# A change to a kernel

A Trainium2 kernel in Tile. Each change is traced through the code before it is run; then its result is given, and at the end why.

## The inputs

From the reference program:

~~~python
D_MODEL = 1024
BATCH = 1
SEQ = 512
DEPTH = 2
CTX_LEN = 256
GRID_W = 64
SGU_HEADS = 4
SGU_HEAD_DIM = 64
SGU_W = SGU_HEADS * SGU_HEAD_DIM
CHUNK = 128
FNET_GROUPS = 4
FNET_GROUP_DIM = 64
FNET_W = FNET_GROUPS * FNET_GROUP_DIM
MLA_HEADS = 4
QK_NOPE_DIM = 128
QK_ROPE_DIM = 64
QK_DIM = QK_NOPE_DIM + QK_ROPE_DIM
V_DIM = 128
Q_LORA = 256
KV_LORA = 128
MLA_W = MLA_HEADS * V_DIM
Q_BLOCK = 128
ROPE_THETA = 10000.0
OFF_U = 0
OFF_V = OFF_U + SGU_W
OFF_F = OFF_V + SGU_W
OFF_Q = OFF_F + FNET_W
OFF_KV = OFF_Q + Q_LORA
OFF_KR = OFF_KV + KV_LORA
IN_W = OFF_KR + QK_ROPE_DIM
MIX_W = SGU_W + FNET_W + MLA_W
N_EXPERTS = 16
EC_FACTOR = 2
D_EXPERT = 512
EPS = 1e-6
kernel_name = "hybrid_dit_sgu_fnet_mla_ecmoe"
_drawn_inputs = setup_inputs
def setup_inputs(seed: int = 0) -> dict:
    key = jax.random.key(seed)
    ks = jax.random.split(key, 22)
    def nrm(k, shape, scale):
        return jax.random.normal(k, shape, jnp.float32) * scale
    return {
        "x": nrm(ks[0], (BATCH, SEQ, D_MODEL), 1.0),
        "c": nrm(ks[1], (BATCH, D_MODEL), 1.0),
        "ctx": nrm(ks[2], (BATCH, CTX_LEN, D_MODEL), 1.0),
        "c_ctx": nrm(ks[3], (D_MODEL,), 1.0),
        "w_ada": nrm(ks[4], (DEPTH, D_MODEL, 6 * D_MODEL), 0.5 * D_MODEL ** -0.5),
        "b_ada": nrm(ks[5], (DEPTH, 6 * D_MODEL), 0.01),
        "w_in": nrm(ks[6], (DEPTH, D_MODEL, IN_W), D_MODEL ** -0.5),
        "sgu_norm": 1.0 + nrm(ks[7], (DEPTH, SGU_W), 0.01),
        "w_sgu": nrm(ks[8], (DEPTH, SGU_HEADS, CHUNK, CHUNK), CHUNK ** -0.5),
        "b_sgu": 1.0 + nrm(ks[9], (DEPTH, SGU_HEADS, CHUNK), 0.01),
        "q_lora_norm": 1.0 + nrm(ks[10], (DEPTH, Q_LORA), 0.01),
        "w_uq": nrm(ks[11], (DEPTH, Q_LORA, MLA_HEADS * QK_DIM), Q_LORA ** -0.5),
        "kv_lora_norm": 1.0 + nrm(ks[12], (DEPTH, KV_LORA), 0.01),
        "w_ukv": nrm(ks[13], (DEPTH, KV_LORA, MLA_HEADS * (QK_NOPE_DIM + V_DIM)), KV_LORA ** -0.5),
        "q_norm": 1.0 + nrm(ks[14], (DEPTH, QK_DIM), 0.01),
        "k_norm": 1.0 + nrm(ks[15], (DEPTH, QK_DIM), 0.01),
        "w_out": nrm(ks[16], (DEPTH, MIX_W, D_MODEL), MIX_W ** -0.5),
        "w_router": nrm(ks[17], (DEPTH, D_MODEL, N_EXPERTS), D_MODEL ** -0.5),
        "w_gate": nrm(ks[18], (DEPTH, N_EXPERTS, D_MODEL, D_EXPERT), D_MODEL ** -0.5),
        "w_up": nrm(ks[19], (DEPTH, N_EXPERTS, D_MODEL, D_EXPERT), D_MODEL ** -0.5),
        "w_down": nrm(ks[20], (DEPTH, N_EXPERTS, D_EXPERT, D_MODEL), D_EXPERT ** -0.5),
    }
def setup_inputs(seed=0):
    import zlib
    import numpy as np
    out = dict(_drawn_inputs(seed))
    spreads = {}
    factors = {'ctx': 4.679,
     'b_ada': 4.495,
     'sgu_norm': 8.0,
     'b_sgu': 8.0,
     'q_lora_norm': 8.0,
     'kv_lora_norm': 8.0,
     'q_norm': 8.0,
     'k_norm': 8.0}
    for name, (base, spread) in spreads.items():
        noise = np.random.default_rng([zlib.crc32(name.encode()), seed]).standard_normal(out[name].shape)
        drawn = base * np.exp(spread * noise) if base else spread * noise
        out[name] = __import__('jax').numpy.asarray(drawn.astype(out[name].dtype))
    for name, factor in factors.items():
        out[name] = (out[name] * factor).astype(out[name].dtype)
    return out
~~~

## The kernel

This version passes the check below. Parts that the changes do not touch are left out, as marked.

~~~python
import math
from contextlib import ExitStack
import numpy as np
import concourse.bass as bass
import concourse.tile as tile
from concourse import mybir
from concourse.masks import make_identity
from concourse._compat import with_exitstack
F32 = mybir.dt.float32
F32R = mybir.dt.float32r
BF16 = mybir.dt.bfloat16
I32 = mybir.dt.int32
U32 = mybir.dt.uint32
AF = mybir.ActivationFunctionType
OP = mybir.AluOpType
AX = mybir.AxisListType
# ... lines 17 to 25 left out
NT2 = 7
FG2 = (3, 7)
FH = 1
PG = lambda l, p, a: p
AW = lambda l, p, a: a
A1 = lambda l, p, a: a if l else p
RP = {"W2": PG, "W3": AW, "four": AW, "Wuq": AW, "Wo": PG}
OV1 = 4
# ... lines 34 to 40 stand in the diff
FK = 2
@with_exitstack
def tile_hybrid_dit(ctx: ExitStack, tc: tile.TileContext, I: dict, out: bass.AP, mark=lambda s: None):
    nc = tc.nc
    D = 1024
    LT, CT = 4, 2
    NE = 16
    act, dve, pool, pe = nc.scalar, nc.vector, nc.gpsimd, nc.tensor
    cst = ctx.enter_context(tc.tile_pool(name="cst", bufs=1))
    pgp = ctx.enter_context(tc.tile_pool(name="pgp", bufs=NPG))
    wk = ctx.enter_context(tc.tile_pool(name="wk", bufs=2))
    st = ctx.enter_context(tc.tile_pool(name="st", bufs=4))
    ps = ctx.enter_context(tc.tile_pool(name="ps", bufs=1, space=PSUM))
    dr = ctx.enter_context(tc.tile_pool(name="dr", bufs=1, space=DRAM))
    uid = [0]
    def nm(s):
        uid[0] += 1
        return f"{s}{uid[0]}"
    def page(dt=F32):
        return pgp.tile([128, PGW], dt, tag="pg", name=nm("pg"), bufs=NPG)
    def awp(dt=F32):
        return pgp.tile([128, PGW], dt, tag="aw", name=nm("aw"), bufs=NAW)
    def psA():
        return ps.tile([128, 1024], F32, tag="A", name=nm("A"), bufs=2)
    def psB():
        return ps.tile([128, 512], F32, tag="B", name=nm("B"), bufs=4)
    def t4(dt=F32):
        return wk.tile([128, 1024], dt, tag="t4", name=nm("t4"), bufs=NT4)
    def t2(dt=F32):
        return wk.tile([128, 512], dt, tag="t2", name=nm("t2"), bufs=NT2)
    def small(w, dt=F32):
        return st.tile([128, w], dt, tag=f"s{w}", name=nm("s"), bufs=2 if w > 32 else 6)
    def ld(o, i):
        return nc.sync.dma_start(o, i)
    def f(ap):
        return ap.bitcast(F32)
    def copy(o, i, **k):
        act.activation(o, i, AF.Copy, **k)
    def sub(eng, lo, full, hi):
        eng.tensor_tensor(lo, full, f(hi), op=OP.subtract)
# ... lines 81 to 88 stand in the diff
        mm(o, a[1], b[0], False, last)
    def rms(o, ss, n):
        pool.tensor_scalar(o, ss, 1.0 / n, EPS, op0=OP.mult, op1=OP.add)
        e = mhalf[:, :o.shape[-1]]
        if len(o.shape) == 3:
            e = mhalf[:, :1].unsqueeze(1).to_broadcast(list(o.shape))
        pool.tensor_tensor(o, o, e, op=OP.pow)
    def sumsq(acc, src):
        j = t2(BF16) if src.shape[-1] <= 512 else wk.tile([128, 1024], BF16, tag="t2", name=nm("t2"), bufs=NT2)
        act.activation(j[:, :src.shape[-1]], src, AF.Square, accum_out=acc)
# ... lines 99 to 108 left out
    dve.tensor_tensor(sel, ident[:, 0:16], ident[:, 32:48], op=OP.add)
    dve.tensor_tensor(sel, sel, ident[:, 64:80], op=OP.add)
    dve.tensor_tensor(sel, sel, ident[:, 96:112], op=OP.add)
    ccol = cst.tile([128, 2, 8], F32, name="ccol")
    ld(ccol[:, 0, :], I["c"].rearrange("o (p j) -> p (o j)", j=8))
    ld(ccol[:, 1, :], I["c_ctx"].rearrange("(p j) -> p j", j=8))
    cT = cst.tile([128, 8, 32], F32, name="cT")
    pool.memset(cT, 0.0)
    act.activation(cT[:, :, 0:2].rearrange("p j s -> p s j"), ccol, AF.Silu)
    cols = {}
    rows = {}
    mod1 = {}
    mod2 = {}
    adps = {}
    def ada_load(l, hf, u, w):
        v = I["w_ada"][l].rearrange("(p j) n -> p j n", j=8)[:, 2 * u:2 * u + 2]
        for c in range(2):
# ... lines 126 to 139 stand in the diff
            mod1[l] = cst.tile([128, 2, 32], F32, tag="mod1", name=f"mod1_{l}", bufs=2)
            mod2[l] = cst.tile([128, 2, 16], F32, tag="mod2", name=f"mod2_{l}", bufs=2)
        m = mod1[l]
        a = t2()
        copy(a[:, 0:256], p[:, 0:256])
        t = psB()
        for x in range(2):
            pe.transpose(t[:, x * 128:(x + 1) * 128], a[:, x * 128:(x + 1) * 128], ident)
        tv = t[:, 0:256].rearrange("p (b c r w) -> p b c r w", b=2, c=2, r=2)
        def part(v, c):
            return v.rearrange("p (c h r b) -> p c h b r", c=2, h=2, r=2)[:, c, hf]
        for s in range(2):
            for c in range(2):
                dve.tensor_tensor(part(m[:, s, 0:16], c), tv[:, :, c, :, s], part(cols[l][:, 7:23], c), op=OP.add)
        dve.tensor_scalar(m[:, :, 8 + 4 * hf:12 + 4 * hf], m[:, :, 8 + 4 * hf:12 + 4 * hf], 1.0, None, op0=OP.add)
    def ada_unit(l, g, j):
        if j == 0:
            adps[l, g] = psB()
        p = adps[l, g]
        w = awp()
        ld(w[:, 0:2048], I["w_ada"][l].rearrange("(p j) n -> p j n", j=8)[:, j, g * 2048:(g + 1) * 2048])
        for q in range(4):
            mm(p[32 * q:32 * q + 32, :], cT[:, j, :], w[:, q * 512:(q + 1) * 512], j == 0, j == 7)
# ... lines 163 to 165 left out
    def ada_finish(l, g):
        p = adps[l, g]
        a = t2()
        copy(a, p)
        m = mod1[l]
        t = psB()
# ... lines 172 to 176 left out
        for s in range(2):
            dve.tensor_tensor(m[:, s, o:o + 8].rearrange("p (j q) -> p q j", j=2), tv[:, :, js[0]:js[1], s], bv,
                              op=OP.add)
        m = mod2[l]
        for kh in range(2):
            t = psB()
            for k in range(4):
                for h in range(2):
                    mm(t[64 * h:64 * h + 64, k * 128:(k + 1) * 128], a[:, 4 * kh + k::8], ident, True, True)
            tv = t.rearrange("p (k j w) -> p k j w", k=4, j=4)
            for h in range(2):
                o = (0 if g == 1 else 8) + 4 * kh
                dst = m[64 * h:64 * h + 64, :, o:o + 4]
                j = (2 if g == 1 else 0) + h
                bv = cols[l][64 * h:64 * h + 64, 55 + 8 * (g - 1) + 4 * kh:59 + 8 * (g - 1) + 4 * kh]
                dve.tensor_tensor(dst.rearrange("p s k -> p k s"), tv[64 * h:64 * h + 64, :, j, 0:2],
                                  bv.unsqueeze(2).to_broadcast([64, 4, 2]), op=OP.add)
        if g == 2:
            dve.tensor_scalar(m[:, :, 8:16], m[:, :, 8:16], 1.0, None, op0=OP.add)
    def gate_b(g, l, which, s):
        for h in range(2):
            p = psB()
            for k in range(4):
                c = 16 + 8 * (which - 1) + 4 * h + k
                pe.transpose(p[:, k * 128:(k + 1) * 128], mod1[l][:, s, c:c + 1].to_broadcast([128, 128]), ident)
# ... lines 202 to 214 left out
    def after(a, b):
        tc.add_manual_dep(a.ins, b.ins.name, mybir.DependencyInfo(mybir.DependencyClass.Sync,
                                                                  mybir.DependencyReason.DATA), reason="order")
# ... lines 218 to 224 left out
    def fill(n):
        for _ in range(min(n, len(queue))):
            mark("+ada")
            queue.pop(0)()
            mark("-ada")
# ... lines 230 to 238 left out
    def load_rows(l, r, kn):
        def src(o, n):
            return bass.AP(tensor=I["rowp"].tensor, offset=I["rowp"].offset + l * 640 + o, ap=[[0, 128], [1, n]])
        ld(r, src(0, 512))
        ld(kn, src(512, 128))
        rows[l] = r
    def load_w(src, c0, n, scale=None, later=None, rp=page):
        K = src.shape[0] // 128
        kk = max(1, 2048 // n)
        W = []
        v = src.rearrange("(k p) n -> p k n", p=128)
        for i, k0 in enumerate(range(0, K, kk)):
            m = min(kk, K - k0)
            raw, hi, lo = rp(), page(F32R), page(F32R)
            rv = raw[:, 0:m * n].rearrange("p (k n) -> p k n", k=m)
            hm = m if later is None else m // 2
            for j in range(0, m, hm):
                ld(rv[:, j:j + hm], v[:, k0 + j:k0 + j + hm, c0:c0 + n])
            def fin(i=i, k0=k0, m=m, hi=hi, lo=lo, raw=raw, rv=rv):
                if scale is not None:
                    for j in range(m):
                        dve.tensor_scalar(rv[:, j], rv[:, j], scale[:, k0 + j:k0 + j + 1], None, op0=OP.mult)
                copy(hi[:, 0:m * n], raw[:, 0:m * n])
                sub(pool if i % 2 else dve, lo[:, 0:m * n], raw[:, 0:m * n], hi[:, 0:m * n])
            def part(j, eng, m=m, hi=hi, lo=lo, raw=raw):
                c = slice(j * n, (j + m // 2) * n)
                copy(hi[:, c], raw[:, c])
                sub(eng, lo[:, c], raw[:, c], hi[:, c])
            if later is None:
                fin()
            else:
                later.append(lambda p=part: p(0, dve))
                later.append(lambda p=part, m=m: p(m // 2, pool))
            for j in range(m):
                W.append((hi[:, j * n:(j + 1) * n], lo[:, j * n:(j + 1) * n]))
        return W
    def proj_k(o, H, L, a, W, k, K):
        mm3(o, (H[k][:, a * 128:(a + 1) * 128], L[k][:, a * 128:(a + 1) * 128]), W[k], k == 0, k == K - 1)
    def proj(o, H, L, a, W, fl=()):
        for k in range(len(W)):
            proj_k(o, H, L, a, W, k, len(W))
            if k in fl:
                fill(1)
    def steps(n, *stages):
        S = len(stages)
        def one(i):
            for z in range(S):
                if 0 <= i - z < n:
                    stages[z](i - z)
        return [lambda i=i: one(i) for i in range(n + S - 1)]
# ... lines 289 to 293 left out
        for _, i, j in todo:
            chains[i][j]()
    def rope(tab, src, a, dst, nh):
# ... lines 297 to 305 left out
        dve.tensor_tensor(dst, src, cs.unsqueeze(1).to_broadcast([128, nh, 64]), op=OP.mult)
        dve.tensor_tensor(dst, dst, b[:, 0:64 * nh].rearrange("p (h e) -> p h e", h=nh), op=OP.add)
    def layer(l):
        last = l == 1
        win = I["w_in"][l]
# ... lines 311 to 314 left out
        def ln1_load(s):
            n = CT if s else LT
            src = (c_d if s else x_d) if l == 0 else (xc_d if s else None)
            pgs = [page()[:, 0:2048].rearrange("p (a d) -> p a d", a=2) for _ in range(n // 2)]
            for a in range(n):
                if src is not None:
                    ld(pgs[a // 2][:, a % 2], src[a * 128:(a + 1) * 128, :])
            return pgs
        def ln1(s, pgs):
            n = CT if s else LT
            ss, r = small(4), small(4)
            for a in range(n):
                xa = xi = pgs[a // 2][:, a % 2]
                if l and s == 0:
                    xi = xres[a // 2][:, a % 2]
                sumsq(ss[:, a:a + 1], xi)
                rms(r[:, a:a + 1], ss[:, a:a + 1], D)
                dve.tensor_scalar(xa, xi, r[:, a:a + 1], None, op0=OP.mult)
        w1f = []
        if l == 0:
            load_cols(0)
            xl = ln1_load(0)
            wa = [ada_load(0, 0, u, page()) for u in range(4)]
            W1 = load_w(win, 768, 448, later=w1f)
            wb = [ada_load(0, 1, u, page()) for u in range(4)]
            xcx = ln1_load(1)
            ln1(0, xl)
            mark("+ada")
            for u in range(4):
                ada_half(0, 0, u, wa[u])
            mark("-ada")
            load_cols(1)
        else:
            W1 = load_w(win, 768, 448)
            xl, xcx = ln1_load(0), ln1_load(1)
            ln1(0, xl)
            ln1(1, xcx)
        mark("ht")
        HS = {}
        raws = {}
        pgl, pgc = page(), page()
        rope_t = pgc[:, 1024:1536].rearrange("p (c a d) -> p c a d", c=2, a=4)
        krs = pgc[:, 1536:1920].rearrange("p (i e) -> p i e", i=6)
        def ht_step(s, pgs, hi, lo, i):
            n = CT if s else LT
            w = n * 128
            g = 4 // n
            m = mod1[l]
            t = psB()
            for z in range(g):
                k = i * g + z
                for a in range(n):
                    pe.transpose(t[:, z * w + a * 128:z * w + (a + 1) * 128],
                                 pgs[a // 2][:, a % 2, k * 128:(k + 1) * 128], ident)
            for z in range(g):
                k = i * g + z
                kk = 2048 // w
                o = (k % kk) * w
                h_, l_ = hi[k // kk][:, o:o + w], lo[k // kk][:, o:o + w]
                src = t[:, z * w:(z + 1) * w]
                act.activation(h_, src, AF.Identity, scale=m[:, s, 8 + k:9 + k], bias=m[:, s, k:k + 1])
                u = t2()
                dve.tensor_scalar(u[:, :w], src, m[:, s, 8 + k:9 + k], m[:, s, k:k + 1], op0=OP.mult, op1=OP.add)
                sub(pool if k % 2 else dve, l_, u[:, :w], h_)
# ... lines 379 to 470 stand in the diff
            i = 2 * j
            act.activation(upv[:, i:i + 2], tv[:, :, 0:256], AF.Gelu_apprx_tanh)
            act.activation(vv, tv[:, :, 256:512], AF.Gelu_apprx_tanh)
            for z in range(2):
                sumsq(sv[:, i + z:i + z + 1], vv[:, z])
            rms(rv[:, i:i + 2], sv[:, i:i + 2], 256)
            for z in range(2):
# ... lines 478 to 483 stand in the diff
        flv = flo[:, 0:1536].rearrange("p (i e) -> p i e", i=6)
        for j in range(npair):
            s, a0 = (0, 2 * j) if j < 2 else (1, 0)
            t = psB()
            for z in range(2):
                proj(t[:, z * 256:(z + 1) * 256], HS[s][0], HS[s][1], a0 + z, W3)
                fill(FG3)
            i = 2 * j
            split(t.rearrange("p (z e) -> p z e", z=2), fhv[:, i:i + 2], flv[:, i:i + 2])
        mark("cT")
        rq, rkv = small(8), small(8)
        cTp = {}
        kvpg = page(F32R)
        for s in (0, 1):
            n = CT if s else LT
            w = n * 128
            q_too = not (last and s)
# ... lines 501 to 503 left out
            for a in range(n):
                i = a + 4 * s
                d = raws[s, a]
                if q_too:
                    dve.tensor_scalar(d[:, 0:256], d[:, 0:256], rq[:, i:i + 1], None, op0=OP.mult)
                dve.tensor_scalar(d[:, 256:384], d[:, 256:384], rkv[:, i:i + 1], None, op0=OP.mult)
            def tpose(ft, hi, lo):
                t = psB()
                for a in range(n):
                    pe.transpose(t[:, a * 128:(a + 1) * 128], raws[s, a][:, ft * 128:(ft + 1) * 128], ident)
                split(t[:, 0:w], hi, lo)
                cTp[s, ft] = (hi, lo)
            if q_too:
                qpg = page(F32R)
# ... lines 518 to 521 left out
        after(dve.tensor_tensor(rows[l][:, 256:384], rows[l][:, 256:384], pgc[:, 1920:2048], op=OP.mult), g1_end)
        raw = krs[:, 0:6]
        pool.tensor_tensor(raw, raw, rows[l][:, 448:512].unsqueeze(1).to_broadcast([128, 6, 64]), op=OP.mult)
        kb = t2()[:, 0:256].rearrange("p (a c z i) -> p a c z i", a=4, c=2, z=2)
        kv5 = krs[:, 0:4].rearrange("p a (c z i) -> p a c z i", c=2, z=2)
        sn5 = rope_t[:, 1].rearrange("p a (c z i) -> p a c z i", c=2, z=2)
        for z in range(2):
            for c in range(2):
                pool.tensor_tensor(kb[:, :, c, z], kv5[:, :, c, 1 - z], sn5[:, :, c, z], op=OP.mult)
        dve.tensor_tensor(krs[:, 0:4], krs[:, 0:4], rope_t[:, 0], op=OP.mult)
        dve.tensor_tensor(kv5, kv5, kb, op=OP.add)
# ... lines 533 to 536 left out
        def ypages(s, k0, k1):
            n = CT if s else LT
            w = n * 128
            per = 1024 // w
            for k in range(k0, k1):
                if (k - k0) % per == 0:
                    p = page(F32R)
                o = ((k - k0) % per) * 2 * w
                yT[s, k] = (p[:, o:o + w], p[:, o + w:o + 2 * w])
        mark("sgu")
        ni = 4 if last else 6
# ... lines 548 to 614 left out
        for s in streams:
            def mk(s=s):
# ... lines 617 to 671 left out
        def q_post(i):
# ... lines 673 to 680 left out
            dst = qr[:, 0:256] if s == 0 else q[:, 512:768]
# ... lines 682 to 783 left out
        def att_p(n):
            s, h, a = units[n]
            t = aS[n]
            W = 256 if s else 768
# ... lines 788 to 865 left out
        WT = {}
# ... lines 867 to 874 left out
        def wout_stages(s):
            n = CT if s else LT
            w = n * 128
            src = c_d if s else x_d
            C = WT[s] = dict(ss=small(8), r=small(4))
            g = g1p[:, s * 1024:(s + 1) * 1024]
            ys = ([yT[s, k][0] for k in range(8)], [yT[s, k][1] for k in range(8)])
            C["aff"] = t2()
            if l == 0 and s == 0:
                for z in range(2):
                    xres[z] = page()[:, 0:2048].rearrange("p (a d) -> p a d", a=2)
                for a in range(LT):
                    ld(xres[a // 2][:, a % 2], src[a * 128:(a + 1) * 128, :])
            if s:
                xc = page()[:, 0:2048].rearrange("p (a d) -> p a d", a=2)
                for a in range(n):
                    ld(xc[:, a], src[a * 128:(a + 1) * 128, :])
            for a in range(n):
                C["x", a] = xc[:, a] if s else xres[a // 2][:, a % 2]
            def w_mm(a, h):
                t = C["t", a, h] = psA()[:, 0:512]
                proj(t, ys[0], ys[1], a, Wo[h])
            def w_add(a, h):
                xt, t = C["x", a], C["t", a, h]
                hs = slice(h * 512, (h + 1) * 512)
                u = t2()
                dve.tensor_tensor(u, t, g[:, hs], op=OP.mult)
                dve.tensor_tensor(xt[:, hs], xt[:, hs], u, op=OP.add)
                act.activation(t2()[:, 0:512], xt[:, hs], AF.Square, scale=1.0 / 32,
                               accum_out=C["ss"][:, 2 * a + h:2 * a + h + 1])
            def w_post(a):
# ... lines 906 to 911 left out
                pool.tensor_scalar(r, ss[:, 0:1], ss[:, 1:2], EPS, op0=OP.add, op1=OP.add)
                pool.tensor_tensor(r, r, mhalf[:, 0:1], op=OP.pow)
                dve.tensor_scalar(u, xt, r, None, op0=OP.mult)
                pool.dma_start(xr_d[s][a * 128:(a + 1) * 128, :], u)
            def w_t(a):
                t = [psB(), psB()]
# ... lines 918 to 921 left out
            def w_r(a):
                hT = C["h", a]
                t = psB()
                for k in range(8):
                    mm(t[32 * (k % 4):32 * (k % 4) + 32, 384:512], wr[:, k, :], hT[:, k * 128:(k + 1) * 128],
                       k < 4, k >= 4)
                lgs = t2()[:, 0:128]
                copy(lgs, t[:, 384:512])
                lg = t[:, 0:16]
                mm(lg, lgs, sel, True, True)
                mx, sm, af = small(1), small(1), small(16)
                dve.reduce_max(mx, lg, axis=AX.X)
                dve.tensor_scalar(mx, mx, -1.0, None, op0=OP.mult)
                act.activation(af, lg, AF.Exp, bias=mx, accum_out=sm)
                dve.reciprocal(sm, sm)
                dve.tensor_scalar(af, af, sm, None, op0=OP.mult)
                pe.transpose(t[0:16, 128:256], af, ident)
# ... lines 939 to 964 stand in the diff
            gc = cst.tile([128, 16], F32, tag=f"gc{s}", name=nm("gc"), bufs=1)
            for o in (0, 16):
                dve.tensor_copy(gc[0:64, o // 2:o // 2 + 8], t[0:64, o:o + 16:2])
                dve.tensor_copy(gc[64:128, o // 2:o // 2 + 8], t[64:128, o + 1:o + 16:2])
            ig = cst.tile([64, 16], I32, tag=f"ig{s}", name=nm("ig"), bufs=1)
            dve.tensor_copy(ig, t[0:64, 16:32])
            sc = ig
            if s:
                sc = cst.tile([64, 16], I32, tag="isc", name=nm("isc"), bufs=1)
                dve.tensor_scalar(sc, t[0:64, 16:32], 2.0, hcol, op0=OP.mult, op1=OP.add)
            R[s] = (gc, ig, sc)
        Wt = {}
        M = {}
        def wpages(names, p, kt):
            kk = kt // 2
            n = 2048 // kk
            for z in range(2):
                for name, i in ((name, i) for name in names for i in range(2)):
                    g = awp() if (kt == 4 and z == 1) else page()
                    wload(g[:, 0:2048], I[name][l, 2 * p + i].rearrange("(p k) n -> p (k n)", k=kt)
# ... lines 985 to 987 left out
        def loads_gu(p):
            if p < 8:
                mark("moe")
                wpages(("w_gate", "w_up"), p, 8)
        def loads_d(p):
            if p < 8:
                mark("moe")
                wpages(("w_down",), p, 4)
        xc2 = xc_d.rearrange("n (h d) -> (n h) d", h=2)
        def prep(s, p):
            ig = R[s][1]
            xg = t4()
            if s == 0:
                for i in range(2):
                    e = 2 * p + i
                    pool.indirect_dma_start(out=xg[64 * i:64 * i + 64], out_offset=None, in_=xr_d[0],
                                            in_offset=bass.IndirectOffsetOnAxis(ap=ig[:, e:e + 1], axis=0))
            else:
                for i in range(4):
                    e = 2 * p + i
                    pool.indirect_dma_start(out=xg[32 * i:32 * i + 32], out_offset=None, in_=xr_d[1],
                                            in_offset=bass.IndirectOffsetOnAxis(ap=ig[0:32, e:e + 1], axis=0))
            M["xg", s, p] = xg
        def prep_t(s, p):
            xg = M["xg", s, p]
            t = [psB(), psB()]
# ... lines 1014 to 1020 left out
        def gu(s, p):
            xs = M["xs", s, p]
            if s == 0:
                t = psA()
                for z, name in enumerate(("w_gate", "w_up")):
                    for k in range(8):
                        for i in range(2):
                            mm(t[64 * i:64 * i + 64, z * 512:(z + 1) * 512],
                               xs[:, k * 128 + 64 * i:k * 128 + 64 * i + 64], Wt[name, p, i, k], k == 0, k == 7)
                hd = t2()
                act.activation(hd, t[:, 0:512], AF.Silu)
                dve.tensor_tensor(hd, hd, t[:, 512:1024], op=OP.mult)
            else:
                t = psB()
                for k in range(8):
                    for q in range(4):
                        i = q % 2
                        b = k * 128 + 64 * (p % 2) + 32 * i
                        mm(t[32 * q:32 * q + 32], xs[:, b:b + 32], Wt["w_up" if q >= 2 else "w_gate", p, i, k],
                           k == 0, k == 7)
                hd = t2()
                act.activation(hd[64:128], t[0:64], AF.Silu)
                dve.tensor_tensor(hd[64:128], hd[64:128], t[64:128], op=OP.mult)
            M["hd", s, p] = hd
        def th_(s, p):
            hd = M["hd", s, p]
            t = psB()
            r = slice(64, 128) if s else slice(0, 128)
            w = 64 if s else 128
            for k in range(4):
                pe.transpose(t[:, k * w:(k + 1) * w], hd[r, k::4], ident[r, r])
            hT = t2()
            copy(hT[:, 0:4 * w], t[:, 0:4 * w])
            M["hT", s, p] = hT
        def dn(s, p):
            hT = M["hT", s, p]
            gc, ig, sc = R[s]
            t = psB() if s else psA()
            if s == 0:
                for k in range(4):
                    for h in range(2):
                        for i in range(2):
                            mm(t[64 * i:64 * i + 64, h * 512:(h + 1) * 512],
                               hT[:, k * 128 + 64 * i:k * 128 + 64 * i + 64],
                               Wt["w_down", p, i, k][:, h * 512:(h + 1) * 512], k == 0, k == 3)
                yh, yl = t4(F32R), t4(F32R)
                for h in range(2):
                    hs = slice(h * 512, (h + 1) * 512)
                    dve.scalar_tensor_tensor(t[:, hs], t[:, hs], gc[:, p:p + 1], gb[:, hs], op0=OP.mult, op1=OP.mult)
                copy(yh, t)
                sub(dve, yl, t, yh)
                oh = t2(F32R)
                dve.tensor_scalar(oh, iota, gc[:, 8 + p:9 + p], None, op0=OP.is_equal)
                M["y", p] = (yh, yl, oh)
                return
            for k in range(4):
                for q in range(4):
                    i, h = q // 2, q % 2
                    mm(t[32 * q:32 * q + 32, 0:512], hT[:, k * 64 + 32 * i:k * 64 + 32 * i + 32],
                       Wt["w_down", p, i, k][:, h * 512:(h + 1) * 512], k == 0, k == 3)
            y = t2()
            dve.scalar_tensor_tensor(y, t[:, 0:512], gc[:, p:p + 1], gh, op0=OP.mult, op1=OP.mult)
            for i in range(2):
                e = 2 * p + i
                pool.indirect_dma_start(out=xc2, out_offset=bass.IndirectOffsetOnAxis(ap=sc[:, e:e + 1], axis=0),
                                        in_=y[64 * i:64 * i + 64], in_offset=None, compute_op=OP.add)
        def scat(p):
            yh, yl, oh = M["y", p]
            for a in range(LT):
                xa = xres[a // 2][:, a % 2]
                for h in range(2):
                    hs = slice(h * 512, (h + 1) * 512)
                    t = psB()
                    o1 = oh[:, a * 128:(a + 1) * 128]
                    mm(t, o1, yh[:, hs], True, False)
                    mm(t, o1, yl[:, hs], False, True)
                    dve.tensor_tensor(xa[:, hs], xa[:, hs], t, op=OP.add)
                if last and p == 7:
                    ld(out_d[a * 128:(a + 1) * 128, :], xa)
        if not last:
            mark("wout1")
            n1, m1, d1, p1, q1, r1 = wout_stages(1)
            mark("wout0")
            n0, m0, d0, p0, q0, r0 = wout_stages(0)
            T = [(m1, d1, a) for a in range(n1)] + [(m0, d0, a) for a in range(n0)]
            skew(len(T), lambda i: T[i][0](T[i][2], 0), lambda i: T[i][1](T[i][2], 0))
            mark("wout1")
            skew(n1, lambda a: m1(a, 1), p1, q1)
            mark("wout0")
            m0(0, 1)
            for a in range(n1):
                r1(a)
            router_a(1)
            router_b(1)
            prep(1, 0)
            loads_gu(0)
            loads_gu(1)
            mark("wout0")
            skew(n0, lambda a: m0(a, 1) if a else None, p0, q0, r0)
# ... lines 1120 to 1125 stand in the diff
            mark("wout0")
            router_b(0)
        else:
            mark("wout0")
            n0, m0, d0, p0, q0, r0 = wout_stages(0)
            skew(n0, lambda a: m0(a, 0), lambda a: d0(a, 0))
            skew(n0, lambda a: m0(a, 1), p0, q0, r0)
            loads_gu(0)
# ... lines 1134 to 1139 stand in the diff
            loads_d(0)
            prep(0, 0)
            prep(0, 1)
            prep_t(0, 0)
            gu(0, 0)
            for p in range(8):
                loads_gu(p + 2)
                loads_d(p + 1)
                if p + 1 < 8:
                    prep_t(0, p + 1)
                if p + 2 < 8:
                    prep(0, p + 2)
                if p + 1 < 8:
                    gu(0, p + 1)
                th_(0, p)
                dn(0, p)
                if p:
                    scat(p - 1)
            scat(7)
        else:
            loads_d(0)
            prep(0, 0)
            prep(0, 1)
            prep_t(0, 0)
            gu(0, 0)
            for p in range(8):
                loads_gu(p + 2)
                loads_d(p + 1)
                if p + 1 < 8:
                    prep_t(0, p + 1)
                if p + 2 < 8:
                    prep(0, p + 2)
                if p % 2 == 0 and p + 2 < 8:
                    prep(1, p + 2)
                if p + 1 < 8:
                    gu(0, p + 1)
                th_(0, p)
                dn(0, p)
                if p % 2 == 1 and p + 1 < 8:
                    prep_t(1, p + 1)
                if p and p + 1 < 8:
                    gu(1, p + 1)
                th_(1, p)
                dn(1, p)
                if p:
                    scat(p - 1)
            scat(7)
    for l in range(2):
        if l:
            for hf in range(2):
                for u in range(4):
                    queue.append(lambda hf=hf, u=u: ada_half(1, hf, u, ada_load(1, hf, u, awp())))
        for g in (1, 2):
            for j in range(8):
# ... lines 1194 to 1196 left out
    mark(f"free {tile.free_sbuf_bytes_per_partition(tc)}")
def _consts():
# ... lines 1199 to 1202 left out
    rope = np.zeros((2, 512, 64), f32)
    for c, pos in enumerate((n // 64, n % 64)):
        ang = (pos.astype(f32)[:, None] * freqs.astype(f32)).astype(f32).astype(np.float64)
        rope[0, :, c * 32:c * 32 + 16] = np.cos(ang)
        rope[0, :, c * 32 + 16:c * 32 + 32] = np.cos(ang)
        rope[1, :, c * 32:c * 32 + 16] = -np.sin(ang)
        rope[1, :, c * 32 + 16:c * 32 + 32] = np.sin(ang)
# ... lines 1210 to 1220 left out
    return {"rope": rope, "dftn": dftn, "dftd": dftd}
def _arrays(inputs):
# ... lines 1223 to 1227 left out
    for l in range(2):
        cp.append(np.concatenate([a["b_sgu"][l].T, a["q_lora_norm"][l].reshape(2, 128).T,
                                  a["kv_lora_norm"][l].reshape(1, 128).T, a["b_ada"][l].reshape(48, 128).T,
                                  a["b_ada"][l, 3072:4096].reshape(128, 8),
                                  a["b_ada"][l, 4096:5120].reshape(128, 8)], axis=1))
    o["colp"] = np.ascontiguousarray(np.stack(cp))
    o["rowp"] = np.ascontiguousarray(np.concatenate([a["sgu_norm"], a["q_norm"], a["k_norm"][:, 128:],
                                                         a["k_norm"][:, :128]], axis=1))
    o.update(_consts())
    return {k: np.ascontiguousarray(v) for k, v in o.items()}
_OUTS = [((1, 512, 1024), "float32")]
def kernel(**inputs):
# ... lines 1240 to 1244 left out
    for name, a in _arrays(inputs).items():
        arrays[f"in_{name}_dram"] = a
        args[name] = nc.dram_tensor(f"in_{name}_dram", a.shape, mybir.dt.from_np(a.dtype), kind="ExternalInput").ap()
    shape, dtype = _OUTS[0]
    o = nc.dram_tensor("out_0_dram", shape, mybir.dt.from_np(np.dtype(dtype)), kind="ExternalOutput").ap()
# ... lines 1250 to 1253 left out
~~~

## The check

Each version is built for the chip and then run in the instruction-level simulator with its race detector on. The run must end, and the outputs must be finite and agree with the reference within bounds. A version can fail by a data race, a semaphore race, a deadlock, NaN or inf, wrong values, a read of memory that it has not written, or a refusal by the build. The simulator fills memory that was never written with NaN and refuses most reads of bytes that still belong to an earlier tile. Tile gives a tile its slot at its first write; tiles of one tag take their slots in the order in which the code first writes them, while other ready work may be reordered; a deadlock over slots is found when the kernel is built.

## Change 1, to the kernel above

~~~diff
--- before.py
+++ after.py
@@ -34,7 +34,7 @@
 OV2 = 0
 XW = 4
 KVS = lambda m, p, r, s, t: (m, p, r, s, t)
-FS = 1
+FS = 2
 FG3 = 1
 FX = 0
 FQ = 1
@@ -81,8 +81,10 @@
     def split(src, hi, lo, eng=None):
         copy(hi, src)
         sub(eng or dve, lo, src, hi)
+    lastmm = [None]
     def mm(o, a, b, first, last):
-        pe.matmul(o, a, b, start=first, stop=last, skip_group_check=True)
+        lastmm[0] = pe.matmul(o, a, b, start=first, stop=last, skip_group_check=True)
+        return lastmm[0]
     def mm3(o, a, b, first, last):
         mm(o, a[0], b[0], first, False)
         mm(o, a[0], b[1], False, False)
@@ -126,14 +128,16 @@
             ld(w[:, 0:2048].rearrange("p (j c n) -> p j c n", j=2, c=2)[:, :, c],
                v[:, :, c * 1024 + hf * 512:c * 1024 + (hf + 1) * 512])
         return w
-    def ada_half(l, hf, u, w):
+    def ada_half(l, hf, u, w, dep=None):
         if u == 0:
             adps[l, 0, hf] = psB()
         p = adps[l, 0, hf]
         for j in range(2):
             for q in range(4):
-                mm(p[32 * q:32 * q + 32, 0:256], cT[:, 2 * u + j, :],
-                   w[:, j * 1024 + q * 256:j * 1024 + (q + 1) * 256], u + j == 0, u + j == 4)
+                x = mm(p[32 * q:32 * q + 32, 0:256], cT[:, 2 * u + j, :],
+                       w[:, j * 1024 + q * 256:j * 1024 + (q + 1) * 256], u + j == 0, u + j == 4)
+                if dep and j + q == 0:
+                    after(x, dep)
         if u < 3:
             return
         if hf == 0:
@@ -379,92 +383,110 @@
                 HS[s][0].append(h_)
                 HS[s][1].append(l_)
         ssq, sskv, sskr = small(8), small(8), small(8)
-        for s in (0, 1):
+        hl, acc, w2f = {}, {}, []
+        def ht(s, i):
+            mark("ht")
+            if s not in HS:
+                n = CT if s else LT
+                HS[s] = ([], [])
+                hl[s] = [page(F32R) for _ in range(n // 2)], [page(F32R) for _ in range(n // 2)]
+            ht_step(s, xcx if s else xl, *hl[s], i)
+        def g1(s, i):
+            mark("ht")
             n = CT if s else LT
-            pgs = xcx if s else xl
-            HS[s] = ([], [])
-            hi = [page(F32R) for _ in range(n // 2)]
-            lo = [page(F32R) for _ in range(n // 2)]
             nq = 0 if (last and s) else 256
-            acc = [psA() for _ in range(n // 2)]
-            g = 4 // n
-            wd = nq + 192
-            def g1(i):
-                for z in range(g):
-                    k = i * g + z
-                    Wk = [None] * k + [tuple(x[:, 256 - nq:448] for x in W1[k])]
-                    for a in range(n):
-                        proj_k(acc[a // 2][:, (a % 2) * 512:(a % 2) * 512 + wd], HS[s][0], HS[s][1], a, Wk, k, 8)
-            if s:
-                W2 = load_w(win, 0, 512, rp=RP["W2"](l, page, awp))
-            else:
-                load_rows(l, pgl[:, 1536:2048], pgc[:, 1920:2048])
-                ld(rope_t, I["rope"].rearrange("c (a p) d -> p c a d", p=128))
-            if l == 0 and s == 0:
-                def hts(k):
-                    mark("ht")
-                    ht_step(s, pgs, hi, lo, k)
-                def adb(u):
-                    mark("+ada")
-                    ada_half(0, 1, u, wb[u])
-                    mark("-ada")
-                hts(0)
-                w1f[0]()
-                hts(1)
-                w1f[1]()
-                hts(2)
-                w1f[2]()
-                adb(0)
-                hts(3)
-                w1f[3]()
-                adb(1)
-                g1(0)
-                adb(2)
-                g1(1)
-                adb(3)
-                for k in range(2, 8):
-                    if k < 6:
-                        hts(k + 2)
-                    mark("ht")
-                    g1(k)
-                    if k == 2:
-                        ln1(1, xcx)
-                    if k >= 4:
-                        fill(FS)
-            else:
-                for x in steps(8 // g, lambda i: ht_step(s, pgs, hi, lo, i), g1):
-                    x()
-                    fill(FH)
+            if s not in acc:
+                if s:
+                    acc[s] = [psB()[:, 0:nq + 192] for _ in range(2)]
+                else:
+                    p2 = [psA() for _ in range(2)]
+                    acc[s] = [p2[a // 2][:, (a % 2) * 512:(a % 2) * 512 + nq + 192] for a in range(4)]
+            for k in range(i * (4 // n), (i + 1) * (4 // n)):
+                Wk = [None] * k + [tuple(x[:, 256 - nq:448] for x in W1[k])]
+                for a in range(n):
+                    proj_k(acc[s][a], HS[s][0], HS[s][1], a, Wk, k, 8)
+        def g1_post(s):
+            n = CT if s else LT
+            nq = 0 if (last and s) else 256
             for a in range(n):
-                i = a + 4 * s
                 dst = (pgc if s else pgl)[:, a * 384:(a + 1) * 384]
-                src = acc[a // 2][:, (a % 2) * 512:(a % 2) * 512 + wd]
-                dve.tensor_copy(dst[:, 256 - nq:384], src[:, 0:wd - 64])
-                copy(krs[:, i], src[:, wd - 64:wd])
+                src = acc[s][a]
+                dve.tensor_copy(dst[:, 256 - nq:384], src[:, 0:nq + 128])
+                copy(krs[:, a + 4 * s], src[:, nq + 128:nq + 192])
                 raws[s, a] = dst
+        def squares(o, src, junk):
+            n = src.shape[1]
+            jv = junk[:, 0:n * src.shape[2]].rearrange("p (a e) -> p a e", a=n)
+            act.activation(jv, src, AF.Square)
+            return dve.reduce_sum(o, jv, axis=AX.X)
+        def g1_sq(s):
+            n = CT if s else LT
             rv3 = (pgc if s else pgl)[:, 0:384 * n].rearrange("p (a e) -> p a e", a=n)
             sl = slice(4 * s, 4 * s + n)
-            def squares(o, src, junk):
-                jv = junk[:, 0:n * src.shape[2]].rearrange("p (a e) -> p a e", a=n)
-                act.activation(jv, src, AF.Square)
-                return dve.reduce_sum(o, jv, axis=AX.X)
             squares(sskv[:, sl], rv3[:, :, 256:384], t2())
-            if nq:
+            if not (last and s):
                 squares(ssq[:, sl], rv3[:, :, 0:256], t4())
-            g1_end = squares(sskr[:, sl], krs[:, sl], t2())
-        mark("G2")
-        W3 = load_w(win, 512, 256, rp=RP["W3"](l, page, awp))
+            return squares(sskr[:, sl], krs[:, sl], t2())
+        def consts():
+            load_rows(l, pgl[:, 1536:2048], pgc[:, 1920:2048])
+            ld(rope_t, I["rope"].rearrange("c (a p) d -> p c a d", p=128))
+        if l == 0:
+            def adb(u):
+                mark("+ada")
+                ada_half(0, 1, u, wb[u], lastmm[0])
+                mark("-ada")
+            ht(0, 0)
+            w1f[0]()
+            ht(0, 1)
+            w1f[1]()
+            ht(0, 2)
+            w1f[2]()
+            g1(0, 0)
+            adb(0)
+            ht(0, 3)
+            w1f[3]()
+            g1(0, 1)
+            adb(1)
+            g1(0, 2)
+            adb(2)
+            adb(3)
+            ht(0, 4)
+            ht(0, 5)
+            g1(0, 3)
+            W2 = load_w(win, 0, 512, later=w2f, rp=RP["W2"](l, page, awp))
+            consts()
+            fill(FS)
+            ln1(1, xcx)
+            for k in range(4, 8):
+                if k < 6:
+                    ht(0, k + 2)
+                g1(0, k)
+                fill(FS)
+        else:
+            ht(0, 0)
+            consts()
+            for k in range(8):
+                if k < 7:
+                    ht(0, k + 1)
+                if k == 3:
+                    W2 = load_w(win, 0, 512, later=w2f, rp=RP["W2"](l, page, awp))
+                g1(0, k)
         rv, sv = small(8), small(8)
         up, vhi, vlo = page(), page(F32R), page(F32R)
         upv = up[:, 0:1536].rearrange("p (i e) -> p i e", i=6)
         vhv = vhi[:, 0:1536].rearrange("p (i e) -> p i e", i=6)
         vlv = vlo[:, 0:1536].rearrange("p (i e) -> p i e", i=6)
         npair = 2 if last else 3
-        for j in range(npair):
+        g2t = {}
+        def g2(j, z):
+            mark("G2")
             s, a0 = (0, 2 * j) if j < 2 else (1, 0)
-            t = psA()
-            for z in range(2):
-                proj(t[:, z * 512:(z + 1) * 512], HS[s][0], HS[s][1], a0 + z, W2, FG2)
+            if z == 0:
+                g2t[j] = psA()
+            t = g2t[j]
+            proj(t[:, z * 512:(z + 1) * 512], HS[s][0], HS[s][1], a0 + z, W2, FG2)
+            if z == 0:
+                return
             tv = t.rearrange("p (z e) -> p z e", z=2)
             v = t2()
             vv = v.rearrange("p (z e) -> p z e", z=2)
@@ -478,6 +500,29 @@
                 dve.scalar_tensor_tensor(vv[:, z], vv[:, z], rv[:, i + z:i + z + 1], rows[l][:, 0:256],
                                          op0=OP.mult, op1=OP.mult)
             split(vv, vhv[:, i:i + 2], vlv[:, i:i + 2])
+        for x in w2f:
+            x()
+        g1_post(0)
+        ht(1, 0)
+        ht(1, 1)
+        g2(0, 0)
+        g1(1, 0)
+        ht(1, 2)
+        g2(0, 1)
+        g1(1, 1)
+        ht(1, 3)
+        g2(1, 0)
+        g1(1, 2)
+        g1(1, 3)
+        g1_post(1)
+        g1_sq(0)
+        g1_end = g1_sq(1)
+        mark("G2")
+        W3 = load_w(win, 512, 256, rp=RP["W3"](l, page, awp))
+        g2(1, 1)
+        for j in range(2, npair):
+            g2(j, 0)
+            g2(j, 1)
         mark("G3")
         fhi, flo = page(F32R), page(F32R)
         fhv = fhi[:, 0:1536].rearrange("p (i e) -> p i e", i=6)
@@ -939,26 +984,45 @@
                 dve.tensor_copy(C["aff"][0:16, a * 128:(a + 1) * 128], t[0:16, 128:256])
             return n, w_mm, w_add, w_post, w_t, w_r
         R = {}
-        def router_a(s):
-            n = CT if s else LT
-            w = n * 128
-            aa = [WT[s]["aff"][0:16, 0:w], t2()[0:16, 0:w]]
-            cap = 2 * w // NE
-            tk = t2()[0:16]
-            vals, xf, ix = tk[:, 0:128], tk[:, 128:256], tk[:, 256:320].bitcast(U32)
+        def top(s, c0, w, cap):
+            aff = WT[s]["aff"]
+            b2 = t2()[0:16]
+            aa = [aff[0:16, c0:c0 + w], b2[:, 0:w]]
+            vals, ix = b2[:, 256:256 + cap], b2[:, 320:320 + cap].bitcast(U32)
             for q in range(cap // 8):
                 v8 = vals[:, 8 * q:8 * q + 8]
                 dve.max(v8, aa[q % 2])
                 if q < cap // 8 - 1:
                     dve.match_replace(aa[(q + 1) % 2], v8, aa[q % 2], -1.0)
                 dve.max_index(ix[:, 8 * q:8 * q + 8], v8, aa[q % 2])
-            R[s] = dict(vals=vals, xf=xf, ix=ix, cap=cap)
+            xf = b2[:, 384:384 + cap]
+            if c0:
+                dve.tensor_scalar(xf, ix, float(c0), None, op0=OP.add)
+            else:
+                dve.tensor_copy(xf, ix)
+            return vals, xf
+        def router_a(s):
+            R[s] = top(s, 0, 256, 32 if s else 64)
+        def router_m(s):
+            va, xa = R[s]
+            vb, xb = top(s, 256, 256, 64)
+            rv, rx = vb[:, ::-1], xb[:, ::-1]
+            m = t2()[0:16]
+            mk, dx = m[:, 0:64], m[:, 64:128]
+            dve.tensor_tensor(mk, va, rv, op=OP.is_ge)
+            dve.tensor_tensor(dx, xa, rx, op=OP.subtract)
+            dve.tensor_tensor(va, va, rv, op=OP.max)
+            dve.tensor_tensor(dx, dx, mk, op=OP.mult)
+            dve.tensor_tensor(xa, dx, rx, op=OP.add)
         def router_b(s):
-            vals, xf, ix, cap = (R[s][x] for x in ("vals", "xf", "ix", "cap"))
-            for q in range(1, 128 // cap):
-                dve.tensor_copy(vals[:, q * cap:(q + 1) * cap], vals[:, 0:cap])
-            for q in range(128 // cap):
-                dve.tensor_copy(xf[:, q * cap:(q + 1) * cap], ix[:, 0:cap])
+            va, xa = R[s]
+            cap = 32 if s else 64
+            tk = t2()[0:16]
+            vals, xf = tk[:, 0:128], tk[:, 128:256]
+            dve.tensor_copy(vals.rearrange("p (q c) -> p q c", c=cap),
+                            va.unsqueeze(1).to_broadcast([16, 128 // cap, cap]))
+            dve.tensor_copy(xf.rearrange("p (q c) -> p q c", c=cap),
+                            xa.unsqueeze(1).to_broadcast([16, 128 // cap, cap]))
             t = psB()
             pe.transpose(t[:, 0:16], vals, ident[0:16, 0:16])
             pe.transpose(t[:, 16:32], xf, ident[0:16, 0:16])
@@ -1120,6 +1184,7 @@
             prep_t(1, 0)
             mark("wout0")
             router_a(0)
+            router_m(0)
             mark("moe")
             gu(1, 0)
             gu(1, 1)
@@ -1134,6 +1199,7 @@
             loads_gu(1)
             mark("wout0")
             router_a(0)
+            router_m(0)
             router_b(0)
         mark("moe")
         if last:
~~~

### Trace

1. Hunks in order.
   - `FS` goes from 1 to 2, so more queue items are drained per `fill`.
   - `mm` returns its matmul and stores it in `lastmm[0]`.
   - `ada_half` gains `dep`, an order edge on its first matmul.
   - The projection section is rewritten as `ht`, `g1`, `g1_post`, `g1_sq`, `consts`. The context accumulators move from tag A to tag B. W2 is loaded with `later=w2f`.
   - G2 becomes `g2(j, z)`, woven with the context stream's `ht` and `g1`.
   - The router becomes `top`, `router_a`, `router_m`, `router_b` on t2 tiles. Two calls to `router_m(0)` are added.

2. `ada_half(0, 1, u, wb[u], lastmm[0])`: could the edge be None or form a cycle? Its first use follows `g1(0, 0)`, which has issued matmuls. The argument is evaluated before the call, so it names an earlier matmul, and `after(x, dep)` points backwards. Start flag `u + j == 0` and stop flag `u + j == 4` are unchanged: the first trip u=0, j=0 starts each quadrant, and the last is u=3, j=1. No cycle arises.

3. Layer 0 stream order against modulation. `ht_step` reads `m[:, s, 8 + k:9 + k]`. Columns k = 4..7 come from hf=1, finished in `adb(3)`, and `ht(0, 4)` is written after `adb(3)`. `ht` runs 0..3, then 4, 5, then 6 and 7 at loop k=4 and 5. `g1(0, k)` runs 0, 1, 2, 3, then 4..7, each after its `ht`. `w1f` has four parts covering k pairs 0-1, 2-3, 4-5, 6-7. `g1(0, 0)` needs part 0, and all four have run before `g1(0, 1)`. All operands are written first.

4. Layer 1 stream: `ht(0, 0)`, then `ht(0, k + 1)` before `g1(0, k)`, last `ht(0, 7)` at k=6. The context stream has n=2 and g=2, so `ht(1, i)` makes k = 2i and 2i+1, and `g1(1, i)` loops `range(2i, 2i + 2)`. i=3 gives k=6, 7, with stop at k=7. With `last and s`, nq=0: the width is 192, the `W1[k]` slice is 256:448, and `g1_post` copies 128 columns to `dst[:, 256:384]` and 64 to `krs`. The shapes agree.

5. Who writes W2 and rows before `g2`? W2 has n=512, kk=4, so two groups with m=4. `part` covers j=0..1 and j=2..3 of each, giving four entries, all run by `for x in w2f: x()` before `g2(0, 0)`. `consts()` sets `rows[l]` and `rope_t` in both branches. `ln1(1, xcx)` precedes `ht(1, 0)` in both. `pgl` and `pgc` regions are disjoint: in `pgl` 0:1536 raws and 1536:2048 rows; in `pgc` 0:768 raws, 1024:1536 rope, 1536:1920 krs, 1920:2048 kn. Each read has its writer.

6. PSUM tag A, two slots: `acc[0]` takes both, each token tile in its own bank at offset 0 or 512. `g1_post(0)` reads them out before `g2(0, 0)` in code order. `g2t[0]` and `g2t[1]` then use the freed slots. Tile's tracking orders the reuse.

7. Tag B, four slots: is there a deadlock? `acc[1]` holds two from `g1(1, 0)` until `g1_post(1)`. The ada queue holds at most one `adps`, its items being sequential. One remains for `ht_step`'s `t` or for the single `t` that `ada_finish` takes at a time. Each such tile is released by its own readers, which need nothing from a later B tile. Neither context accumulator shares a bank, since each is its own 2 KiB tile, so a start flag clears nothing live. The cycle does not close.

8. Page tag. NPG is not printed. In layer 1 the old code at the context `ht` held HS0 4, W1 4, W2 4, xcx 1, pgl and pgc 2, xres 2, HS1 2 = 19, so at least 19 were available. The new code reaches the same 19 at `ht(1, 0)`. It then wants `up`, `vhi`, `vlo` at `g2(0, 1)` while W1 and xcx are still in use: 22. Can those three writes block for ever? W1's release needs `g1(1, 1..3)`, xcx's needs `ht(1, 3)`; both write only HS1 pages already holding slots, B tiles and t2 tiles. Blocked work holds `g2t[0]` and one `v`; `g2t[1]` has the second A slot, and six t2 slots remain. Other ready work may be reordered, so W1 drains and the three get slots. Before that, at W2's raw loads, layer 1 holds 17; `ht(0, 4)` has already touched the second HS0 pages. Layer 0 lacks xres and has two spare, even if hidden queue items take pages slightly sooner.

9. Tag s8, six slots: `rv` and `sv` are now written before `sskv`. That makes five live with `ssq` and `sskr`; `rq` is sixth, and `rkv` reuses a slot after the last `g2`, which is written before it. This fits.

10. `g1_end = g1_sq(1)` is the returned reduction, and the later `after(..., g1_end)` still points backwards. `ssq[:, 4:6]` is unwritten in layer 1, and its reader is gated by `q_too`; the lines reading it are left out.

11. Queue: layer 1 lost its `fill(FH)` calls. Layer 0's section makes 5 × 2 = 10 fills against 4 + 5 = 9 earlier. Where the queue is finally drained for layer 1's gates stands in left-out lines, so that point stays undecided.

12. `top`: b2 is 512 wide: scratch 0:256, vals 256:320, ix 320:384, xf 384:448. No overlap. `match_replace` alternates between aff[c0:c0+256] and b2, so the first `top` leaves aff 256:512 intact for `router_m`. Odd q writes only its own half. The U32 index converts to fp32 exactly, plus 256 for the second half. b2's bytes are all written before they are read.

13. `router_m`: are the top 64 of 512 correct? Two descending lists of 64, element i against reversed element 63-i: the maxima are exactly the top 64 set. `mk` and `dx` are computed before `va` is overwritten; then `dx*mk + rx` gives xa or rx, exact for small integers. The order is no longer sorted, but gather, gate and one-hot all use the same pairing. All operands start at partition 0. `vb[:, ::-1]` is a step of -1, which the Trainium skill's VectorE page names as a legal step; whether the builder's slice accepts it is not printed.

14. `router_b`: with cap 64 the broadcast is [16, 2, 64], with cap 32 it is [16, 4, 32]; both fill 128 columns as the old copies did. R[s] is then replaced by (gc, ig, sc). The first b2 stays live in t2 across `gu(1, ·)`, as `tk` did before, one slot. The second b2 and `m` release at once.

15. Weighing: no step found a fault. The riskiest new accesses are the reversed slice in `router_m` and the slot pressure during woven G2. The second is closed by `g1(1, 3)` needing no new page. The forecast is a pass, with residual doubt on the reversed slice and on the unseen queue drain.

Verdict before the run: it passes the check (chance of passing: 80 in 100).

### Result

The version deadlocked.

~~~text
DeadlockException: Deadlock detected!
Tile pg658_3602 (needed by I-3603, InstDMACopy from kernel.py::74) is waiting for a slot of tag 'pg' of pool 'pgp' (bufs=18); all of that tag's slots are held by pg576_3102, pg591_3166, pg592_3167, pg643_3572, pg644_3574, pg645_3576, pg646_3578, pg647_3580, pg648_3582, pg649_3584, pg650_3586, pg651_3588, pg652_3590, pg653_3592, pg654_3594, pg655_3596, pg656_3598, pg657_3600.
If the tiles on a line above must be live at the same time, raise bufs= for their tag or give some of them another tag.
  line 1316, in kernel: with _tile.TileContext(nc) as tc:
~~~

## Why change 1 failed

Another version passed the same check. Against the failing version:

~~~diff
--- before.py
+++ after.py
@@ -69,7 +69,7 @@
     def t2(dt=F32):
         return wk.tile([128, 512], dt, tag="t2", name=nm("t2"), bufs=NT2)
     def small(w, dt=F32):
-        return st.tile([128, w], dt, tag=f"s{w}", name=nm("s"), bufs=2 if w > 32 else 6)
+        return st.tile([128, w], dt, tag=f"s{w}", name=nm("s"), bufs=4 if w == 16 else 6)
     def ld(o, i):
         return nc.sync.dma_start(o, i)
     def f(ap):
@@ -988,14 +988,14 @@
             aff = WT[s]["aff"]
             b2 = t2()[0:16]
             aa = [aff[0:16, c0:c0 + w], b2[:, 0:w]]
-            vals, ix = b2[:, 256:256 + cap], b2[:, 320:320 + cap].bitcast(U32)
+            vals, xf = (st.tile([128, 64], F32, tag="rt", name=nm("rt"), bufs=4)[0:16, 0:cap] for _ in range(2))
+            ix = b2[:, 256:256 + cap].bitcast(U32)
             for q in range(cap // 8):
                 v8 = vals[:, 8 * q:8 * q + 8]
                 dve.max(v8, aa[q % 2])
                 if q < cap // 8 - 1:
                     dve.match_replace(aa[(q + 1) % 2], v8, aa[q % 2], -1.0)
                 dve.max_index(ix[:, 8 * q:8 * q + 8], v8, aa[q % 2])
-            xf = b2[:, 384:384 + cap]
             if c0:
                 dve.tensor_scalar(xf, ix, float(c0), None, op0=OP.add)
             else:
@@ -1178,6 +1178,7 @@
             router_b(1)
             prep(1, 0)
             loads_gu(0)
+            loads_d(0)
             loads_gu(1)
             mark("wout0")
             skew(n0, lambda a: m0(a, 1) if a else None, p0, q0, r0)
@@ -1187,7 +1188,8 @@
             router_m(0)
             mark("moe")
             gu(1, 0)
-            gu(1, 1)
+            th_(1, 0)
+            dn(1, 0)
             mark("wout0")
             router_b(0)
         else:
@@ -1223,7 +1225,6 @@
                     scat(p - 1)
             scat(7)
         else:
-            loads_d(0)
             prep(0, 0)
             prep(0, 1)
             prep_t(0, 0)
@@ -1243,10 +1244,11 @@
                 dn(0, p)
                 if p % 2 == 1 and p + 1 < 8:
                     prep_t(1, p + 1)
-                if p and p + 1 < 8:
+                if p + 1 < 8:
                     gu(1, p + 1)
-                th_(1, p)
-                dn(1, p)
+                if p:
+                    th_(1, p)
+                    dn(1, p)
                 if p:
                     scat(p - 1)
             scat(7)
~~~

The refused tile is the last gate/up weight page of expert pair 1 in layer 0. `loads_gu(0)` and `loads_gu(1)` each take 8 `pg` pages, which matches the 16 names pg643 to pg658. The other three holders are likely the two `xres` pages and one gate page. 3 + 15 fills `bufs=18`, so pg658 has to wait until pair 0's weights are released.

That release needs `gu(0, 0)`, hence `prep(0, 0)`, hence the indices from `router_b(0)`. The change gave `router_b` a new `tk = t2()[0:16]`. In layer 0 it stands after `gu(1, 1)`, whose `hd = t2()` is therefore written first. `hd` follows matmuls that read `Wt["w_up", 1, 1, k]` for k = 4..7, which is pg658. Its Silu reads only `t[0:64]`, but the bank is shared with those matmuls, and accesses to one bank by two engines are serialized.

The cycle is pg658, `hd`, `tk`, `router_b(0)`, `gu(0, 0)`, pg658. The deciding rule is the checker's stated one: tiles of one tag are first written in code order. The message names only the page wait, so the `t2` link is derived.

The repair cures it. `gu(1, 1)` leaves the place before `router_b(0)` and moves into the loop after `gu(0, 1)`. `th_(1, 0)` and `dn(1, 0)` take its place and need only pair 0's pages, with `loads_d(0)` moved ahead of `loads_gu(1)`.

On a chip. The build stops while the instructions are being ordered, so no program exists and nothing reaches a chip.

The trace in hindsight. Step 14 went wrong. It says the first `b2` stays live "as `tk` did before, one slot", counting slots without asking when `tk` is first written. Formerly `tk = t2()[0:16]` stood in `router_a`, before `gu(1, 1)`, and `router_b` only reused it. That placement kept the same page wait in the passing kernel from closing into a cycle. The new `tk` comes after `hd`, and following `hd` back to the last `w_up` page closes the cycle.

No step counted pages at `loads_gu(0)` and `loads_gu(1)`: 16 plus the two `xres` pages already makes 18.

Step 8 inferred "at least 19 were available" from adding up nominal lifetimes; the message prints `bufs=18`. Its sum treated every page as live together without checking which could be released early, for instance `xcx` once its transposes are done. Its statement that layer 0 "has two spare" rests on the same count of 19 and falls with it. Step 15's claim that slot pressure was closed looked only at the woven G2 section.

To carry over. When a first write to a shared-tag tile moves later in the code, list the tiles of that tag now written ahead of it. Check that none waits on a load whose slot is freed only by work downstream of the moved write.
